# A change to a kernel

A Trainium2 kernel in raw Bass. Each change is traced through the code before it is run; then its result is given, and at the end why.

## The inputs

From the reference program:

~~~python
D_MODEL = 1024
BATCH = 1
SEQ = 256
DEPTH = 2
CHUNK = 64
D_MIX = D_MODEL
D_A = 3 * D_MIX // 8
A_BLOCK_DIM = 64
A_BLOCKS = D_A // A_BLOCK_DIM
CONV_WIDTH = 4
RG_C = 8.0
B_HEAD_DIM = 64
D_B = 3 * D_MIX // 8
B_HEADS = D_B // B_HEAD_DIM
Q_BLOCK = 128
D_C = D_MIX - D_A - D_B
C_GROUP = 16
C_GROUPS = D_C // C_GROUP
C_STATE = 64
N_IN = 2 * D_A + 3 * D_B + B_HEADS + D_C
D_FF = 2816
ALPHA = (2 * DEPTH) ** 0.25
BETA = (8 * DEPTH) ** -0.25
LN_EPS = 1e-5
RMS_EPS = 1e-6
kernel_name = "hybrid_rglru_fox_s5_macaron_deepnorm"
~~~

The reference program's inputs, by name, type and shape:

~~~text
x: float32 [1, 256, 1024]
ffn1_w_gate: float32 [2, 1024, 2816]
ffn1_w_up: float32 [2, 1024, 2816]
ffn1_w_down: float32 [2, 2816, 1024]
ln1_g: float32 [2, 1024]
ln1_b: float32 [2, 1024]
w_in: float32 [2, 1024, 2182]
conv_w: float32 [2, 4, 384]
conv_b: float32 [2, 384]
rg_w_a: float32 [2, 6, 64, 64]
rg_b_a: float32 [2, 384]
rg_w_x: float32 [2, 6, 64, 64]
rg_b_x: float32 [2, 384]
rg_lambda: float32 [2, 384]
fox_b_f: float32 [2, 6]
s5_a_re: float32 [2, 16, 64]
s5_a_im: float32 [2, 16, 64]
s5_log_dt: float32 [2, 16]
s5_b_re: float32 [2, 16, 64, 16]
s5_b_im: float32 [2, 16, 64, 16]
s5_c_re: float32 [2, 16, 16, 64]
s5_c_im: float32 [2, 16, 16, 64]
s5_d: float32 [2, 256]
s5_w_glu: float32 [2, 256, 256]
mix_norm_g: float32 [2, 1024]
w_out: float32 [2, 1024, 1024]
ln2_g: float32 [2, 1024]
ln2_b: float32 [2, 1024]
ffn2_w_gate: float32 [2, 1024, 2816]
ffn2_w_up: float32 [2, 1024, 2816]
ffn2_w_down: float32 [2, 2816, 1024]
ln3_g: float32 [2, 1024]
ln3_b: float32 [2, 1024]
~~~

## The kernel

This version passes the check below. Parts that the changes do not touch are left out, as marked.

~~~python
from contextlib import ExitStack
from collections import namedtuple
import math
import concourse.bass as bass
from concourse import mybir
ALU = mybir.AluOpType
ACT = mybir.ActivationFunctionType
F32 = mybir.dt.float32
F32R = mybir.dt.float32r
I32 = mybir.dt.int32
P = 128
DEPTH, SEQ, DM, DFF = 2, 256, 1024, 2816
KD = DM // P
TT = SEQ // P
# ... lines 15 to 19 left out
BLK = 4
NBLK = SEQ // BLK
CH = 2 * CGROUP
# ... lines 23 to 25 left out
PC = 256
PAIRS = DFF // PC
RING = 5
FFN_N = 3 * PAIRS
MIX_N = 13
LAYER_N = 2 * FFN_N + MIX_N
FFN_BASE = (0, FFN_N + MIX_N)
MIX_BASE = FFN_N
LEAD = 2
QK_PIECE = 5
def gate_pos(f, q):
    return FFN_BASE[f] + (0 if q == 0 else 3 * q - 1 if q < PAIRS - 1 else 3 * q - 2)
def up_pos(f, q):
    return gate_pos(f, q) + 1
def down_pos(f, q):
    return FFN_BASE[f] + (3 * q + 4 if q < PAIRS - 3 else FFN_N - PAIRS + q)
# ... lines 42 to 48 left out
VCOL, VW = 4 * DA, DB + HEADS
ZPIECES = [None, None, NIN - DC, 0, PC, None, None, None, 2 * PC]
WOUT_ROWS = [3 * PC, 0, PC, 2 * PC]
# ... lines 52 to 57 left out
NPAR = _at
# ... lines 59 to 68 left out
MATS = 6
# ... lines 70 to 73 left out
def trunk(nc, x, w, out):
    ctx = ExitStack()
    with ctx:
        ctx.enter_context(nc.allow_non_contiguous_dma(reason="small parameters"))
        def sb(name, shape, dt=F32):
            return ctx.enter_context(nc.sbuf_tensor(name, shape, dt))
        def shared(plain, rounded, shape):
            with nc.sbuf_tensor(plain, shape, F32) as first:
                pass
            return first, sb(rounded, shape, F32R)
        whi = sb("whi", [P, RING, 8 * PC], F32R)
        raw, wlo = shared("raw", "wlo", [P, RING, 8 * PC])
        xT = sb("xT", [P, KD, 2, SEQ], F32R)
        xT_hi, xT_lo = xT[:, :, 0, :], xT[:, :, 1, :]
        xT_f = sb("xT_f", [P, 2, 4, P])
        xtok = sb("xtok", [P, TT, DM])
        xn = sb("xn", [P, TT, DM])
# ... lines 91 to 97 stand in the diff
        ident = sb("ident", [P, P])
        mask = sb("mask", [P, SEQ])
        tri = sb("tri", [P, SEQ])
        ones = sb("ones", [P, 2])
        eps = sb("eps", [P, 2])
        gidx = sb("gidx", [P, 1], I32)
# ... lines 104 to 110 stand in the diff
        dec = sb("dec", [P, S5_TILES, NBLK])
        u4 = sb("u4", [P, S5_TILES, NBLK + 1])
        cpow = sb("cpow", [P, 2, S5_TILES, BLK + 1, CH])
# ... lines 114 to 129 left out
        flog = sb("flog", [P, TT, HEADS])
        fx = sb("fx", [P, 8, TT, HEADS])
        logf = sb("logf", [P, TT, HEADS])
# ... lines 133 to 136 left out
        gstd = sb("gstd", [P, 3, TT])
        grstd = sb("grstd", [P, 3, TT])
# ... lines 139 to 141 left out
        vv = mixbuf[:, 6:9, :].rearrange("p a n -> p (a n)").rearrange("p (t n) -> p t n", t=TT)
# ... lines 143 to 168 left out
        def head_rows(h):
            return slice(64 * (h % 2), 64 * (h % 2) + 64)
# ... lines 171 to 183 left out
        banks = ctx.enter_context(nc.psum_tensor("bank", [P, 8, 512], F32))
        bank = [banks[:, i, :] for i in range(8)]
        def sem(name):
            return ctx.enter_context(nc.semaphore(name))
        x_loaded = [sem(f"x_loaded{t}") for t in range(TT)]
# ... lines 189 to 193 left out
        parts_added = sem("parts_added")
        lo_done = sem("lo_done")
        pieces_used = sem("pieces_used")
# ... lines 197 to 203 left out
        b_turned = sem("b_turned")
        bst_ready = sem("bst_ready")
# ... lines 206 to 241 left out
        def used(L, pos):
            return L * LAYER_N + pos + 1
        def gate_sums_done(L, f, q):
            return 2 * ((PAIRS - 1) * (2 * L + f) + q) - 1
# ... lines 246 to 270 left out
        def proj_bank(g, q):
            return PROJ_BANKS[g][q]
        PROJ_BEFORE = {(1, 1): (0, 0), (2, 0): (0, 1), (2, 1): (0, 2), (1, 2): (0, 3), (1, 3): (1, 0), (2, 2): (1, 1)}
        PROJ_DONE = {(0, 0): 1, (0, 1): 2, (0, 2): 3, (1, 0): 4, (1, 1): 5, (2, 0): 6, (2, 1): 7, (1, 2): 8, (1, 3): 9,
                     (2, 2): 10}
        PROJ_ADDED = {(0, 0): 1, (0, 1): 2, (0, 2): 3, (0, 3): 4, (1, 0): 5, (1, 1): 6, (2, 0): 7, (2, 1): 8, (1, 2): 9,
# ... lines 277 to 279 left out
        def _(sp):
            rows_in = x[0].rearrange("(t p) n -> p t n", p=P)
            first = piece(raw, 0, 8, PC)
            for t in range(TT):
                sp.dma_start(xtok[:, t, :], rows_in[:, t, :]).then_inc(x_loaded[t], 16)
                sp.dma_start(first[:, 4 * t:4 * t + 4, :], gate_w[0][0, 0][:, 4 * t:4 * t + 4, :])\
                    .then_inc(raw_loaded[0] if t else half_loaded, 16)
            def load(n, src, k, width, cols=slice(None)):
                if n >= RING:
                    sp.wait_ge(pieces_used, n - RING + 1)
# ... lines 290 to 365 left out
            for t in range(TT):
                for h in range(2):
                    cols = slice(h * 512, (h + 1) * 512)
                    sp.wait_ge(out_ready, 2 * t + h + 1)
                    sp.dma_start(rows_out[:, t, cols], xtok[:, t, cols]).then_inc(stored, 16)
            sp.wait_ge(stored, 32 * TT)
        @block.gpsimd
        def _(pool):
# ... lines 374 to 398 left out
            for L in range(DEPTH):
# ... lines 400 to 407 left out
                def scale_rows(owner, n):
                    for t in range(TT):
                        pool.wait_ge(owner.xn_ready, 2 * (TT * n + t) + 2)
# ... lines 411 to 444 left out
                last = slice((BLK - 1) * CH, BLK * CH)
                tab(pool.memset(bpow[:, :, :, last], 0.0))
                for half in range(2):
                    rows = slice(64 * half, 64 * half + 64)
                    cols = slice(last.start + CGROUP * half, last.start + CGROUP * half + CGROUP)
                    tab(pool.tensor_tensor(bpow[rows, 0, :, cols], btmp[rows, 0], btmp[rows, 1], ALU.subtract),
                        settle=False)
                    tab(pool.tensor_tensor(bpow[rows, 1, :, cols], btmp[rows, 2], btmp[rows, 3], ALU.add),
                        settle=half == 1)
                ar, ai = spread(22, CH), spread(23, CH)
                def times_a(re, im, re_out, im_out, sign):
# ... lines 456 to 459 left out
                    tab(pool.tensor_tensor(re_out, ptmp[:, 0], ptmp[:, 1], ALU.subtract if sign > 0 else ALU.add),
                        settle=False)
# ... lines 462 to 530 left out
        def _(act):
# ... lines 532 to 537 left out
            for e in range(4):
# ... lines 539 to 541 left out
                if e == 1:
                    act.wait_ge(half_loaded, 16)
                    A.activation(whi[:, 0, 0:4 * PC], raw[:, 0, 0:4 * PC], ACT.Copy).then_inc(half_hi, 1)
            act.wait_ge(raw_loaded[0], 16)
            A.activation(whi[:, 0, 4 * PC:], raw[:, 0, 4 * PC:], ACT.Copy).then_inc(hi_done, 1)
            for L in range(DEPTH):
# ... lines 548 to 552 left out
                def silu_rows(f, t):
                    if t == 0:
                        act.wait_ge(ly.tok_ready, 2 * f + 1)
                    else:
                        act.wait_ge(pieces_used, used(L, gate_pos(f, 0)))
                    cols = slice(t * PC, (t + 1) * PC)
                    A.activation(silu[:, cols], bank[TOK_BANKS[t][0]][:, 0:PC], ACT.Silu).then_inc(ly.silu_done, 1)
                def silu_pair(f, q):
                    act.wait_ge(parts_added, gate_sums_done(L, f, q))
                    A.activation(silu, silu, ACT.Silu).then_inc(ly.silu_done, 1)
                def low_part(f, q, first, dst):
                    if first == 4:
                        act.wait_ge(pieces_used, used(L, gate_pos(f, q)))
                        act.wait_ge(ly.hid_done, silu_count(f, q - 1))
                    else:
                        act.wait_ge(pieces_used, used(L, up_pos(f, q)))
# ... lines 569 to 571 left out
                    A.activation(dst.rearrange("p (a n) -> p a n", a=2), banks[:, first:first + 2, SEQ:], ACT.Copy)\
                        .then_inc(low_copied, 1)
                def hidden_hi(f, q):
# ... lines 575 to 580 left out
                    if 2 <= q < PAIRS - 1:
                        act.wait_ge(pieces_used, used(L, down_pos(f, q - 2)))
# ... lines 583 to 588 left out
                def ffn(f):
# ... lines 590 to 595 left out
                    for q in range(1, PAIRS - 2):
# ... lines 597 to 603 left out
                        ahead(base + up_pos(f, q + 1))
                        up_part(f, q)
# ... lines 606 to 613 stand in the diff
                            ahead(base + down_pos(f, q))
                    ahead(base + gate_pos(f, PAIRS - 1))
                    ahead(base + up_pos(f, PAIRS - 1))
# ... lines 617 to 629 left out
                    ahead(base + FFN_BASE[f] + FFN_N)
                    ahead(base + FFN_BASE[f] + FFN_N + 1)
                def outputs_in():
                    act.wait_ge(c_turned, L + 1)
# ... lines 634 to 642 stand in the diff
                    act.wait_ge(k_summed, L + 1)
                    for g in range(4):
                        A.activation(ksb[:, g::4, :], bank[4][g * CH:(g + 1) * CH, 0:2 * P], ACT.Copy).then_inc(k_evac, 1)
# ... lines 646 to 653 left out
                def exponentials():
                    act.wait_ge(par_ready, L + 1)
                    A.activation(pq[:, 0, :], par[:, ROW["log_dt"]:ROW["log_dt"] + 8], ACT.Exp).then_inc(ly.par_a, 1)
                    A.activation(rg[:, 0, :], par[:, ROW["lam"]:ROW["lam"] + 3], ACT.Abs).then_inc(ly.par_a, 1)
# ... lines 658 to 664 left out
                def layer_norm(n):
                    def deviation(t):
                        act.wait_ge(ly.mv_ready, TT * n + t + 1)
                        A.activation(std[:, t:t + 1], mv[:, t, 1:2], ACT.Sqrt, bias=eps[:, 0:1]).then_inc(ly.std_ready, 1)
                    for t in range(TT):
# ... lines 670 to 673 left out
                                         bank[LN_BANKS[n][t][b]].rearrange("p (a n) -> p a n", a=4), ACT.Copy)\
                                .then_inc(ly.xT_hi_done, 1)
                if L == 0:
# ... lines 677 to 682 stand in the diff
                    if e % 2 == 0:
                        act.wait_ge(ly.z_half, e // 2 + 1)
                    else:
                        act.wait_ge(pieces_used, used(L, MIX_BASE + e // 2))
# ... lines 687 to 729 left out
                def out_hi(tile, src):
                    if tile >= ACT_TILES:
                        act.wait_ge(ly.ob_evac, tile - ACT_TILES + 1)
                    if tile > ACT_TILES:
                        act.wait_ge(pieces_used, used(L, MIX_BASE + 9))
# ... lines 735 to 738 left out
                def group_std(g, n):
                    act.wait_ge(ly.ss_ready, g + 1)
                    A.activation(gstd[:, g, :], bank[2][:, 0:TT], ACT.Sqrt, bias=eps[:, 1:2], scale=1.0 / n)\
# ... lines 742 to 837 left out
                else:
                    for t in range(TT):
                        act.wait_ge(ly.mv_ready, 2 * TT + t + 1)
# ... lines 841 to 843 left out
        def _(vec):
# ... lines 845 to 850 left out
            V.tensor_scalar(oddg[:, 0:1], oddg[:, 1:2], -1.0, 1.0, ALU.mult, ALU.add).then_inc(const_vec, 1)
# ... lines 852 to 866 left out
            for L in range(DEPTH):
# ... lines 868 to 872 left out
                def hidden_rows(f, t):
# ... lines 874 to 880 left out
                    else:
                        vec.wait_ge(pieces_used, used(L, up_pos(f, 0)))
# ... lines 883 to 885 left out
                def hidden(f, q):
                    both = hid.rearrange("p (a n) -> p a n", a=2)
                    vec.wait_ge(low_copied, up_sums_done(L, f, q))
                    V.tensor_tensor(both, banks[:, 6:8, 0:SEQ], both, ALU.add).then_inc(parts_added, 1)
                    vec.wait_ge(parts_added, up_sums_done(L, f, q))
                    vec.wait_ge(ly.silu_done, silu_count(f, q))
                    V.tensor_tensor(hid, silu, hid, ALU.mult).then_inc(ly.hid_done, 1)
                def gate_sums(f, q):
                    both = silu.rearrange("p (a n) -> p a n", a=2)
                    vec.wait_ge(low_copied, gate_sums_done(L, f, q))
                    V.tensor_tensor(both, banks[:, 4:6, 0:SEQ], both, ALU.add).then_inc(parts_added, 1)
                def hidden_lo(f, q):
                    vec.wait_ge(ly.hid_hi, PAIRS * f + q + 1)
                    hi, lo = hid_tiles(q)
# ... lines 900 to 956 left out
                def log1p_series(run, z, z2, acc):
                    for k in (13, 11, 9, 7, 5, 3):
                        run(V.scalar_tensor_tensor(acc, acc, 1.0 / k, z2, ALU.add, ALU.mult))
                    run(V.scalar_tensor_tensor(acc, acc, 1.0, z, ALU.add, ALU.mult))
# ... lines 961 to 963 left out
                re, im = par[:, ROW["a_re"]:ROW["a_re"] + 8], par[:, ROW["a_im"]:ROW["a_im"] + 8]
# ... lines 965 to 969 left out
                def skip_terms():
# ... lines 971 to 976 left out
                    V.tensor_tensor(ksb[:, :, 0:CH], ksb[:, :, 0:CH], dgd[0:CH, :, :], ALU.add).then_inc(k_diag, 1)
                def parameters_in():
                    vec.wait_ge(par_turned, L + 1)
                    V.tensor_copy(par[:, 0:NPAR], bank[5][:, 0:NPAR]).then_inc(par_ready, 1)
                def angles():
# ... lines 982 to 986 left out
                    step(V.tensor_scalar(q(5), q(2), 1.0 / (2 * math.pi), big, ALU.mult, ALU.add))
                    step(V.tensor_scalar(q(5), q(5), -big, None, ALU.add))
# ... lines 989 to 991 left out
                    for c in (c1, c2, c3):
                        step(V.scalar_tensor_tensor(q(2), q(5), -c, q(2), ALU.mult, ALU.add))
# ... lines 994 to 996 left out
                    step(V.tensor_scalar(q(7), q(7), -1.0, math.pi / 2, ALU.mult, ALU.add))
                    assert pv[0] == PAR_V_ANGLE, pv
                def softplus():
                    lam = par[:, ROW["lam"]:ROW["lam"] + 3]
# ... lines 1001 to 1003 left out
                    step(V.tensor_tensor(r(6), r(6), r(2), ALU.add))
                    step(V.tensor_scalar(r(13), r(6), RG_C, None, ALU.mult))
                    step(V.tensor_scalar(r(14), r(6), -RG_C, None, ALU.mult))
                def input_scales():
                    vec.wait_ge(ly.par_a, 7)
                    step(V.scalar_tensor_tensor(q(12), q(8), -2.0, q(8), ALU.mult, ALU.mult))
                    step(V.tensor_scalar(q(10), q(12), 1.0, None, ALU.add))
                    step(V.scalar_tensor_tensor(q(11), q(8), 2.0, q(9), ALU.mult, ALU.mult))
                    step(V.scalar_tensor_tensor(q(13), q(3), 1.0, q(4), ALU.add, ALU.mult))
                    step(V.tensor_tensor(q(13), q(13), q(10), ALU.mult))
                    step(V.tensor_tensor(q(13), q(13), q(12), ALU.add))
# ... lines 1015 to 1017 left out
                    step(V.tensor_tensor(q(15), q(15), q(16), ALU.add))
# ... lines 1019 to 1021 left out
                    step(V.tensor_tensor(q(16), q(16), q(17), ALU.add))
# ... lines 1023 to 1027 left out
                    assert pv[0] == PAR_V_DONE, pv
                def lnstep(ins):
                    ln[0] += 1
# ... lines 1031 to 1037 stand in the diff
                    for q in qs:
                        if g:
# ... lines 1040 to 1065 stand in the diff
                        vec.wait_ge(ly.mv_ready, TT * n + t + 1)
                        for h in range(2):
                            cols = slice(h * 512, (h + 1) * 512)
                            lnstep(V.scalar_tensor_tensor(xn[:, t, cols], xtok[:, t, cols], mv[:, t, 0:1],
                                                          lngb[:, 0, cols], ALU.subtract, ALU.mult))
                            if h == 0:
                                vec.wait_ge(ly.std_ready, TT * n + t + 1)
                                lnstep(V.reciprocal(rstd[:, t:t + 1], std[:, t:t + 1]))
                            settle()
                            V.scalar_tensor_tensor(xn[:, t, cols], xn[:, t, cols], rstd[:, t:t + 1],
                                                   lngb[:, 1, cols], ALU.mult, ALU.add).then_inc(ly.xn_ready, 1)
                    def finish(t):
                        vec.wait_ge(lngb_loaded, 96 * (L + 1))
                        vec.wait_ge(ly.mv_ready, TT * n + t + 1)
                        for h in range(2):
                            cols = slice(h * 512, (h + 1) * 512)
                            lnstep(V.scalar_tensor_tensor(xn[:, t, cols], xtok[:, t, cols], mv[:, t, 0:1],
                                                          lngb[:, 0, cols], ALU.subtract, ALU.mult))
                        vec.wait_ge(ly.std_ready, TT * n + t + 1)
                        lnstep(V.reciprocal(rstd[:, t:t + 1], std[:, t:t + 1]))
                        settle()
                        for h in range(2):
                            cols = slice(h * 512, (h + 1) * 512)
                            V.scalar_tensor_tensor(xtok[:, t, cols], xn[:, t, cols], rstd[:, t:t + 1],
# ... lines 1090 to 1096 stand in the diff
                            vec.wait_ge(ly.xT_hi_done, 2 * (TT * n + t) + b + 1)
                            rows = slice(4 * b, 4 * b + 4)
                            V.tensor_tensor(xT_lo[:, rows, tok],
                                            bank[LN_BANKS[n][t][b]].rearrange("p (a n) -> p a n", a=4),
                                            xT_hi[:, rows, tok].bitcast(F32), ALU.subtract)\
# ... lines 1102 to 1117 left out
                    if n == 0:
                        split_lo(base + FFN_N + 1)
                    elif n == 1:
                        proj_add(1, (2, 3))
# ... lines 1122 to 1134 left out
                def conv(f):
                    for k in range(1, 4):
# ... lines 1137 to 1140 left out
                        V.scalar_tensor_tensor(xa[:, f, :], ax[:, f, k:k + SEQ], prow("conv_w", 3 * k + f),
                                               xa[:, f, :], ALU.mult, ALU.add).then_inc(ly.conv_step, 1)
# ... lines 1143 to 1153 left out
                def s5_turn_back():
# ... lines 1155 to 1161 left out
                    s5step(V.tensor_tensor(gin[:, 0, :], s5_t[:, 0, :], s5_t[:, 3, :], ALU.add))
                    s5step(V.tensor_tensor(gin[:, 1, :], s5_t[:, 1, :], s5_t[:, 2, :], ALU.subtract))
                def s5_scans():
                    s5_done()
                    for r in range(2):
                        s5step(V.tensor_tensor_scan(s5_t[:, r, :], decay, gin[:, r, :], 0.0, ALU.mult, ALU.add))
                def s5_turn_on():
# ... lines 1169 to 1173 left out
                    s5step(V.tensor_tensor(s5_t[:, 1, :], s5_t[:, 3, :], gin[:, 0, :], ALU.add))
# ... lines 1175 to 1244 left out
                def out_lo(tile, src):
                    vec.wait_ge(ly.o_hi, tile + 1)
                    g = {0: 6, 1: 7}.get(tile, tile - 2)
                    hi, lo = out_tile(tile)
                    V.scalar_tensor_tensor(lo, src, prow("mix_g", g), hi.bitcast(F32), ALU.mult, ALU.subtract)\
                        .then_inc(ly.o_lo, 1)
                def group_rstd(g):
                    vec.wait_ge(ly.gstd_done, g + 1)
                    V.reciprocal(grstd[:, g, :], gstd[:, g, :]).then_inc(ly.grstd_done, 1)
# ... lines 1254 to 1316 left out
        def _(pe):
            T = nc.tensor
            def mm3(out, a_hi, a_lo, b_hi, b_lo, first, last):
                T.matmul(out, a_hi, b_hi, start=first, stop=False)
                T.matmul(out, a_hi, b_lo, start=False, stop=False)
                return T.matmul(out, a_lo, b_hi, start=False, stop=last)
# ... lines 1323 to 1331 left out
            for L in range(DEPTH):
                ly, prev = of_layer[L], of_layer[L - 1] if L else None
                base = L * LAYER_N
                def features(n, bnk, second=None):
                    pe.wait_ge(lo_done, n + 1)
                    hi, lo = piece(whi, n, 8, PC), piece(wlo, n, 8, PC)
                    for ft in range(2):
                        if ft and second:
                            pe.wait_ge(*second)
                        c = slice(ft * P, (ft + 1) * P)
                        for k in range(KD):
                            T.matmul(bank[bnk + ft][:, :], hi[:, k, c], xT[:, k, :, :].rearrange("p a n -> p (a n)"),
                                     start=k == 0, stop=False)
                        for k in range(KD):
                            ins = T.matmul(bank[bnk + ft][:, 0:SEQ], lo[:, k, c], xT_hi[:, k, :], start=False,
                                           stop=k == KD - 1)
                    ins.then_inc(pieces_used, 1)
                def rows(n, t, bnk, part=range(KD)):
# ... lines 1350 to 1353 left out
                    hi, lo = piece(whi, n, 8, PC), piece(wlo, n, 8, PC)
                    tok = slice(t * P, (t + 1) * P)
                    for k in part:
                        if (n, t, k) == (0, 0, 4):
                            pe.wait_ge(lo_done, 1)
                        ins = mm3(bank[bnk][:, 0:PC], xT_hi[:, k, tok], xT_lo[:, k, tok], hi[:, k, :], lo[:, k, :],
                                  k == 0, k == KD - 1)
                    return ins
                def first_pair(f):
# ... lines 1363 to 1370 left out
                    if L == 0 and f == 0:
                        rows_ready(1)
                        rows(g, 1, TOK_BANKS[1][0]).then_inc(pieces_used, 1)
                        rows(u, 0, TOK_BANKS[0][1]).then_inc(ly.tok_ready, 1)
                    else:
# ... lines 1376 to 1382 left out
                        rows(g, 1, TOK_BANKS[1][0]).then_inc(pieces_used, 1)
                    pe.wait_ge(ly.silu_done, f * (PAIRS + 1) + 1)
                    rows(u, 1, TOK_BANKS[1][1]).then_inc(pieces_used, 1)
                def turn_hidden(f):
                    pe.wait_ge(ly.hid_done, f * (PAIRS + 1) + 2)
                    for t in range(TT):
                        for ft in range(2):
                            ins = turn(bank[7][:, ft * SEQ + t * P:ft * SEQ + (t + 1) * P],
                                       hid[:, t * PC + ft * P:t * PC + (ft + 1) * P])
                    ins.then_inc(ly.hid_turned, 1)
                def gate(f, q):
# ... lines 1394 to 1396 left out
                    else:
                        pe.wait_ge(parts_added, gate_sums_done(L, f, q - 1))
                        features(base + gate_pos(f, q), 4, (par_ready, L + 1) if f == 0 and q == 2 else None)
                def up(f, q):
# ... lines 1401 to 1403 left out
                    else:
                        pe.wait_ge(parts_added, up_sums_done(L, f, q - 1))
                        features(base + up_pos(f, q), 6)
                def down(f, q):
                    n = base + down_pos(f, q)
                    pe.wait_ge(ly.hid_lo, PAIRS * f + q + 1)
                    pe.wait_ge(lo_done, n + 1)
                    for t in range(TT):
# ... lines 1412 to 1425 stand in the diff
                    pe.wait_ge(parts_added, gate_sums_done(L, 0, 2))
                    for r in range(2):
                        for q in range(2):
# ... lines 1429 to 1438 stand in the diff
                def responses():
# ... lines 1440 to 1446 stand in the diff
                                ins = T.matmul(bank[4][g * CH:(g + 1) * CH, n * P:(n + 1) * P],
                                               bpow[:, r, i, (BLK - 1) * CH:],
# ... lines 1449 to 1451 left out
                def ffn(f):
# ... lines 1453 to 1456 left out
                    if f == 0:
                        pe.wait_ge(dt_spread, L + 1)
                        pe.wait_ge(parts_added, gate_sums_done(L, 0, 1))
# ... lines 1460 to 1464 left out
                        outputs_turned()
                    down(f, 1)
# ... lines 1467 to 1478 stand in the diff
                    if f == 0:
                        pe.wait_ge(k_evac, 4 * L + 4)
# ... lines 1481 to 1483 left out
                    ends = (PAIRS - 3, PAIRS - 2, PAIRS - 1)
                    for q in ends:
                        pe.wait_ge(ly.hid_lo, PAIRS * f + q + 1)
                        pe.wait_ge(lo_done, base + down_pos(f, q) + 1)
                        for h in range(2):
                            ins = down_rows(f, q, 0, h)
                            if q == PAIRS - 1:
                                ins.then_inc(ly.y_ready, 1)
                    for h in range(2):
                        ins = down_rows(f, ends[0], 1, h)
                    ins.then_inc(pieces_used, 1)
                    turned = f == 0 or L < DEPTH - 1
                    down_rows(f, ends[1], 1, 0)
                    if turned:
                        turn_rows(ly, 2 * f, 0, 0)
                    down_rows(f, ends[2], 1, 0).then_inc(ly.y_ready, 1)
# ... lines 1500 to 1506 stand in the diff
                        pe.wait_ge(ly.hid_done, (PAIRS + 1) * (n // 2 + 1))
                        if n == 0:
                            pe.wait_ge(k_evac, 4 * L + 4)
                    for k in range(4):
                        ins = turn(bank[LN_BANKS[n][t][b]][:, k * P:(k + 1) * P],
                                   xn[:, t, (4 * b + k) * P:(4 * b + k + 1) * P])
# ... lines 1513 to 1518 stand in the diff
                    n0, h = base + MIX_BASE + e // 2, e % 2
                    pe.wait_ge(lo_done, n0 + 1)
                    z_free(e)
                    c = slice(h * P, (h + 1) * P)
                    if e in V_EVENTS:
                        hi, lo = piece(whi, n0, 4, VW), piece(wlo, n0, 4, VW)
                        k0 = 4 * (e // 2)
                        for k in part:
                            ins = mm3(bank[z_bank(e)][:, 0:VW], xT_hi[:, k0 + k, c], xT_lo[:, k0 + k, c], hi[:, k, :],
                                      lo[:, k, :], k0 + k == 0, k0 + k == KD - 1)
                        if part[-1] == 3:
                            ins.then_inc(ly.z_half if h == 0 else pieces_used, 1)
                        return
                    hi, lo = piece(whi, n0, 8, PC), piece(wlo, n0, 8, PC)
                    for k in part:
                        ins = mm3(bank[z_bank(e)][:, z_cols(e)], hi[:, k, c], lo[:, k, c], xT_hi[:, k, :],
                                  xT_lo[:, k, :], k == 0, k == KD - 1)
                    if part[-1] == KD - 1:
                        ins.then_inc(ly.z_half if h == 0 else pieces_used, 1)
# ... lines 1538 to 1545 left out
                def s5_outputs():
                    pe.wait_ge(ly.s5_v, S5_V_DONE)
                    pe.wait_ge(kst_ready, 4 * L + 4)
                    for i in range(S5_TILES):
                        dst, j = bank[2][:, i * NBLK:(i + 1) * NBLK], slice(i * NBLK, (i + 1) * NBLK)
# ... lines 1551 to 1590 left out
                def values(*heads):
# ... lines 1592 to 1595 left out
                    for part in range(3):
                        for h in heads:
                            rows = slice(64 * (h % 2), 64 * (h % 2) + 64)
                            col = slice(P, SEQ) if part else slice(0, P)
                            ins = T.matmul(bank[5][rows, col], vv[:, part // 2, 64 * h:64 * h + 64],
                                           probT[h % 2][:, part * P:(part + 1) * P], start=part < 2, stop=part != 1)
                            if part == 2:
# ... lines 1603 to 1610 left out
                def square_sums(g, n, tiles_before):
# ... lines 1612 to 1616 left out
                    for t in range(TT):
# ... lines 1618 to 1621 left out
                def proj_free(g, q):
                    if (g, q) == (0, 0):
                        pe.wait_ge(ly.gate_sig, 6)
                    elif g == 0 and q < 3:
                        pe.wait_ge(ly.z_evac, 14 + q)
                    elif (g, q) in ((0, 3), (1, 0)):
                        pe.wait_ge(ly.l_done, 2 * HEADS)
                    elif (g, q) == (2, 3):
# ... lines 1630 to 1643 stand in the diff
                        proj_free(0, q)
                        proj_part(0, q, 0, True, False)
                        proj_part(0, q, 1, False, True).then_inc(ly.proj_ready if q < 3 else pieces_used, 1)
                def project_rg(t):
                    q0, q1 = 2 * t, 2 * t + 1
                    for tile in (2, 3):
                        for q in (q0, q1):
                            if tile == 2:
                                proj_free(1, q)
                            ins = proj_part(1, q, tile, tile == 2, False)
                    if t == 1:
                        ins.then_inc(pieces_used, 1)
                    for q in (q0, q1):
                        proj_part(1, q, 4, False, True).then_inc(ly.proj_ready, 1)
                def project_attention(t):
                    q0, q1 = 2 * t, 2 * t + 1
                    for q in (q0, q1):
                        proj_free(2, q)
                        ins = proj_part(2, q, 5, True, False)
                    if t == 1:
                        ins.then_inc(pieces_used, 1)
# ... lines 1665 to 1677 stand in the diff
                z_event(1, range(4))
                z_event(3, range(4))
                z_event(4)
# ... lines 1681 to 1742 left out
~~~

## The check

Each version is built for the chip and then run in the instruction-level simulator with its race detector on. The run must end, and the outputs must be finite and agree with the reference within bounds. A version can fail by a data race, a semaphore race, a deadlock, NaN or inf, wrong values, a read of memory that it has not written, or a refusal by the build. The simulator fills memory that was never written with NaN and refuses most reads of bytes that still belong to an earlier tile.

## Change 1, to the kernel above

~~~diff
--- before.py
+++ after.py
@@ -91,7 +91,7 @@
         lngb = sb("lngb", [P, 2, DM])
         act_hi = sb("act_hi", [P, ACT_TILES, SEQ], F32R)
         act_lo = sb("act_lo", [P, ACT_TILES, SEQ], F32R)
-        bn = sb("bn", [P, TT, 2, 6])
+        bn = sb("bn", [P, TT, 4, 6])
         mv = sb("mv", [P, TT, 2])
         std = sb("std", [P, TT])
         rstd = sb("rstd", [P, TT])
@@ -104,7 +104,7 @@
         gbit = sb("gbit", [P, 1], I32)
         oddg = sb("oddg", [P, 2])
         parR = sb("parR", [P, P])
-        par = sb("par", [P, P])
+        par = sb("par", [P, NPAR])
         dtrow = sb("dtrow", [P, 2])
         ct = sb("ct", [P, S5_TILES, NBLK])
         st = sb("st", [P, S5_TILES, NBLK])
@@ -606,8 +606,8 @@
                         if q == 2 and f == 0:
                             outputs_in()
                         hidden_hi(f, q)
-                        if f == 0 and MATS <= q < MATS + 2:
-                            inputs_in(2 * (q - MATS))
+                        if f == 0 and q == MATS:
+                            inputs_in((2, 3), 0)
                         elif f == 0 and q == MATS + 2:
                             responses_in()
                         if q < PAIRS - 3:
@@ -634,9 +634,9 @@
                     for r in range(2):
                         A.activation(cpow[:, r, :, 0, :], bank[5][:, r * SEQ:(r + 1) * SEQ], ACT.Copy)\
                             .then_inc(cpow_ready, 1)
-                def inputs_in(first):
-                    for n in (first, first + 1):
-                        act.wait_ge(b_turned, 4 * L + n + 1)
+                def inputs_in(which, turned):
+                    for k, n in enumerate(which):
+                        act.wait_ge(b_turned, 4 * L + turned + k + 1)
                         A.activation(bst[:, n // 2, 4 * (n % 2):4 * (n % 2) + 4, :], bank[4 + n % 2][:, :], ACT.Copy)\
                             .then_inc(bst_ready, 1)
                 def responses_in():
@@ -677,6 +677,7 @@
                     split_hi(1)
                 ffn(0)
                 layer_norm(0)
+                inputs_in((0, 1), 2)
                 def ahead_mix(m):
                     split_hi(base + MIX_BASE + m + LEAD)
                 def z_wait(e):
@@ -1031,7 +1032,7 @@
                     ins.then_inc(ly.ln_v, 1)
                 def settle():
                     vec.wait_ge(ly.ln_v, ln[0])
-                def proj_add(g, qs):
+                def proj_add(g, qs, part=slice(0, 512)):
                     vec.wait_ge(ly.grstd_done, g + 1)
                     if g == 0:
                         vec.wait_ge(ly.xtok_step, XTOK_SCALED[1])
@@ -1040,26 +1041,36 @@
                             vec.wait_ge(ly.proj_evac, PROJ_ADDED[g - 1, q])
                         if (g, q) in PROJ_DONE:
                             vec.wait_ge(ly.proj_ready, PROJ_DONE[g, q])
+                        elif part.stop == PC:
+                            vec.wait_ge(ly.proj_ready, PROJ_DONE[2, 2] + 1)
                         else:
                             vec.wait_ge(pieces_used, used(L, MIX_BASE + (9 if g == 0 else 12)))
-                        xs = xtok[:, q // 2, (q % 2) * 512:(q % 2 + 1) * 512]
-                        V.scalar_tensor_tensor(xs, bank[proj_bank(g, q)][:, :], grstd[:, g, q // 2:q // 2 + 1], xs,
+                        xs = xtok[:, q // 2, (q % 2) * 512 + part.start:(q % 2) * 512 + part.stop]
+                        V.scalar_tensor_tensor(xs, bank[proj_bank(g, q)][:, part], grstd[:, g, q // 2:q // 2 + 1], xs,
                                                ALU.mult, ALU.add).then_inc(ly.proj_evac, 1)
                 def layer_norm(n):
                     f = n // 2
                     def residual(t, h):
-                        xs = xtok[:, t, h * 512:(h + 1) * 512]
-                        if n == 1:
-                            proj_add(2, (2 * t + h,))
-                            vec.wait_ge(ly.proj_evac, PROJ_ADDED[2, 2 * t + h])
-                        else:
-                            if (t, h) < (1, 1):
-                                vec.wait_ge(ly.y_ready, 3 * f + 2 * t + h + 1)
+                        last = (t, h) == (1, 1)
+                        for half, part in enumerate((slice(0, PC), slice(PC, 512)) if last else (slice(0, 512),)):
+                            xs = xtok[:, t, h * 512 + part.start:h * 512 + part.stop]
+                            if n == 1:
+                                proj_add(2, (2 * t + h,), part)
+                                vec.wait_ge(ly.proj_evac, PROJ_ADDED[2, 2 * t + h] + half)
                             else:
-                                vec.wait_ge(pieces_used, used(L, FFN_BASE[f] + FFN_N - 1))
-                            lnstep(V.scalar_tensor_tensor(xs, bank[2 * t + h][:, :], 0.5, xs, ALU.mult, ALU.add))
-                            settle()
-                        lnstep(V.bn_stats(bn[:, t, h, :], xs))
+                                if half:
+                                    vec.wait_ge(pieces_used, used(L, FFN_BASE[f] + FFN_N - 1))
+                                else:
+                                    vec.wait_ge(ly.y_ready, 4 * f + 2 * t + h + 1)
+                                lnstep(V.scalar_tensor_tensor(xs, bank[2 * t + h][:, part], 0.5, xs, ALU.mult, ALU.add))
+                                settle()
+                            if t == 0:
+                                lnstep(V.bn_stats(bn[:, t, h, :], xs))
+                            elif last:
+                                lnstep(V.bn_stats(bn[:, t, 2 + half, :], xs))
+                            else:
+                                for b in range(2):
+                                    lnstep(V.bn_stats(bn[:, t, b, :], xtok[:, t, b * PC:(b + 1) * PC]))
                     def normalise(t):
                         statistics(t)
                         vec.wait_ge(lngb_loaded, 96 * L + 32 * (n + 1))
@@ -1090,7 +1101,7 @@
                                                    lngb[:, 1, cols], ALU.mult, ALU.add).then_inc(out_ready, 1)
                     def statistics(t):
                         settle()
-                        V.bn_aggr(mv[:, t, :], bn[:, t, :, :].rearrange("p a b -> p (a b)")).then_inc(ly.mv_ready, 1)
+                        V.bn_aggr(mv[:, t, :], bn[:, t, 0:2 + 2 * t, :].rearrange("p a b -> p (a b)")).then_inc(ly.mv_ready, 1)
                     def lower_rows(t):
                         tok = slice(t * P, (t + 1) * P)
                         for b in range(2):
@@ -1412,14 +1423,14 @@
                         for h in range(2):
                             ins = down_rows(f, q, t, h)
                     ins.then_inc(pieces_used, 1)
-                def down_rows(f, q, t, h):
+                def down_rows(f, q, t, h, part=slice(0, 512)):
                     n = base + down_pos(f, q)
                     hi, lo = piece(whi, n, 2, DM), piece(wlo, n, 2, DM)
                     a_hi, a_lo = hid_tiles(q)
-                    tok, col = slice(t * P, (t + 1) * P), slice(h * 512, (h + 1) * 512)
+                    tok, col = slice(t * P, (t + 1) * P), slice(h * 512 + part.start, h * 512 + part.stop)
                     for k in range(2):
-                        ins = mm3(bank[2 * t + h][:, :], a_hi[:, k, tok], a_lo[:, k, tok], hi[:, k, col], lo[:, k, col],
-                                  q == 0 and k == 0, q == PAIRS - 1 and k == 1)
+                        ins = mm3(bank[2 * t + h][:, part], a_hi[:, k, tok], a_lo[:, k, tok], hi[:, k, col], lo[:, k, col],
+                                  q == 0 and k == 0, q == PAIRS - 1 and k == 1 and part.stop == 512)
                     return ins
                 def outputs_turned():
                     pe.wait_ge(ly.tab_step, TAB_C)
@@ -1429,10 +1440,9 @@
                             ins = turn(bank[5][:, (2 * r + q) * P:(2 * r + q + 1) * P],
                                        cexp[:, q, r, :, :].rearrange("p a b -> p (a b)"))
                     ins.then_inc(c_turned, 1)
-                def inputs_turned(first):
+                def inputs_turned(which):
                     pe.wait_ge(ly.tab_step, TAB_B)
-                    pe.wait_ge(parts_added, gate_sums_done(L, 0, MATS + first // 2))
-                    for n in (first, first + 1):
+                    for n in which:
                         for i in range(4):
                             ins = turn(bank[4 + n % 2][:, i * P:(i + 1) * P], bpow[:, n // 2, 4 * (n % 2) + i, :])
                         ins.then_inc(b_turned, 1)
@@ -1440,7 +1450,6 @@
                     pe.wait_ge(ly.tab_step, TAB_CPOW)
                     pe.wait_ge(parts_added, gate_sums_done(L, 0, MATS + 2))
                     for n in range(2):
-                        pe.wait_ge(bst_ready, 4 * L + n + 3)
                         for r in range(2):
                             for g in range(4):
                                 i = 4 * n + g
@@ -1467,12 +1476,13 @@
                     for q in range(3, PAIRS - 2):
                         if f == 0 and q == 3:
                             pe.wait_ge(cpow_ready, 2 * L + 2)
-                        elif f == 0 and q in (MATS + 1, MATS + 2):
-                            pe.wait_ge(bst_ready, 4 * L + 2 * (q - MATS))
+                        elif f == 0 and q == MATS + 1:
+                            pe.wait_ge(bst_ready, 4 * L + 2)
                         gate(f, q)
                         up(f, q)
-                        if f == 0 and MATS <= q < MATS + 2:
-                            inputs_turned(2 * (q - MATS))
+                        if f == 0 and q == MATS:
+                            pe.wait_ge(parts_added, gate_sums_done(L, 0, MATS))
+                            inputs_turned((2, 3))
                         elif f == 0 and q == MATS + 2:
                             responses()
                         down(f, q - 1)
@@ -1500,7 +1510,8 @@
                     if turned:
                         turn_rows(ly, 2 * f, 0, 1)
                     down_rows(f, ends[1], 1, 1).then_inc(pieces_used, 1)
-                    down_rows(f, ends[2], 1, 1).then_inc(pieces_used, 1)
+                    down_rows(f, ends[2], 1, 1, slice(0, PC)).then_inc(ly.y_ready, 1)
+                    down_rows(f, ends[2], 1, 1, slice(PC, 512)).then_inc(pieces_used, 1)
                 def turn_rows(ly, n, t, b):
                     pe.wait_ge(ly.xn_ready, 2 * (TT * n + t) + b + 1)
                     if t == 0 and b == 0 and n != 1:
@@ -1513,6 +1524,8 @@
                     ins.then_inc(ly.xT_turned, 1)
                 ffn(0)
                 def z_free(e):
+                    if e == 4:
+                        pe.wait_ge(bst_ready, 4 * L + 4)
                     if e >= 6:
                         pe.wait_ge(ly.z_evac, {6: 2, 7: 4}.get(e, e - 3))
                 def z_event(e, part=range(KD)):
@@ -1630,14 +1643,15 @@
                         pe.wait_ge(ly.gstd_done, 3)
                     else:
                         pe.wait_ge(ly.proj_evac, PROJ_ADDED[PROJ_BEFORE[g, q]])
-                def proj_part(g, q, tile, first, last):
+                def proj_part(g, q, tile, first, last, part=slice(0, 512)):
                     n, half = base + MIX_BASE + 9 + tile // 2, tile % 2
                     pe.wait_ge(ly.o_lo, tile + 1)
                     pe.wait_ge(lo_done, n + 1)
                     hi, lo = piece(whi, n, 2, DM), piece(wlo, n, 2, DM)
-                    tok, col = slice((q // 2) * P, (q // 2 + 1) * P), slice((q % 2) * 512, (q % 2 + 1) * 512)
+                    tok = slice((q // 2) * P, (q // 2 + 1) * P)
+                    col = slice((q % 2) * 512 + part.start, (q % 2) * 512 + part.stop)
                     a_hi, a_lo = out_tile(tile)
-                    return mm3(bank[proj_bank(g, q)][:, :], a_hi[:, tok], a_lo[:, tok], hi[:, half, col],
+                    return mm3(bank[proj_bank(g, q)][:, part], a_hi[:, tok], a_lo[:, tok], hi[:, half, col],
                                lo[:, half, col], first, last)
                 def project_s5(qs):
                     for q in qs:
@@ -1665,13 +1679,17 @@
                         turn_rows(ly, 1, 0, 0)
                         turn_rows(ly, 1, 0, 1)
                     for q in (q0, q1):
-                        proj_part(2, q, 6, False, False)
-                        proj_part(2, q, 7, False, True).then_inc(ly.proj_ready if q < 3 else pieces_used, 1)
+                        for part in (slice(0, PC), slice(PC, 512)) if q == 3 else (slice(0, 512),):
+                            proj_part(2, q, 6, False, False, part)
+                            ins = proj_part(2, q, 7, False, part.stop == 512, part)
+                            ins.then_inc(pieces_used if q == 3 and part.start else ly.proj_ready, 1)
                 pe.wait_ge(ly.xT_lo_done, 2)
                 z_event(0, range(4))
                 z_event(2, range(0, 2))
+                inputs_turned((0,))
                 turn_rows(ly, 0, 1, 0)
                 z_event(2, range(2, 3))
+                inputs_turned((1,))
                 turn_rows(ly, 0, 1, 1)
                 z_event(2, range(3, 4))
                 pe.wait_ge(ly.xT_lo_done, 4)
~~~

### Trace

1. The hunks, in order.
- `bn` goes from `[P, TT, 2, 6]` to `[P, TT, 4, 6]`, adding 96 bytes per partition. `par` narrows from 128 columns to `NPAR`.
- ACT `inputs_in` now takes `(2, 3), 0` at q == MATS and `(0, 1), 2` after `layer_norm(0)`. It touches banks 4 and 5, `b_turned`, `bst`, `bst_ready`.
- `proj_add` takes a column `part`; `residual` splits (1, 1) into two halves. They touch `proj_ready`, `proj_evac`, `y_ready`, `bn`. `statistics` aggregates `0:2 + 2 * t`.
- PE `down_rows` takes `part`. `inputs_turned` loses its `parts_added` wait, which moves to the caller. `responses` loses `bst_ready`. The gate wait stays only at MATS + 1.
- The last `down_rows` becomes two calls: `y_ready`, then `pieces_used`.
- `z_free(4)` gains `bst_ready >= 4L + 4`. `proj_part` takes `part`, and q == 3 of attention is issued as two halves. `inputs_turned((0,))` and `((1,))` move among the z events.

2. Space and `par`. The printed write is `V.tensor_copy(par[:, 0:NPAR], bank[5][:, 0:NPAR])`, which fills the narrower tensor exactly. The printed readers index by `ROW[...]`. The ROW table is left out, so its extent cannot be listed here. Growth from `bn` is at most 96 bytes, before what `par` gives back.

3. `b_turned` and `bst_ready`. In layer L, `inputs_turned((2, 3))` raises `b_turned` to 4L+1 and 4L+2. ACT waits 4L+0+0+1 and 4L+0+1+1, reading bank 4 for n=2 and bank 5 for n=3, which matches `bank[4 + n % 2]`. Later n=0 raises it to 4L+3 and n=1 to 4L+4, and ACT waits for those with `turned` = 2. For L=1 the numbers are 5, 6, 7, 8. The counts agree.

4. Removed waits in `responses`. It writes bank 4 at q = MATS + 2. The bank's n=2 content is evacuated before `gate(f, MATS + 1)`, since PE waits `bst_ready >= 4L + 2` there. PE issues `responses` after that wait, and it also waits `gate_sums_done(L, 0, MATS + 2)`. The later n=0 and n=1 transposes are not yet written. The removed waits are covered.

5. Does the late n=0 transpose overwrite something in bank 4? The FFN's last readers precede the `hid_done` wait in `turn_rows(ly, 0, 0, 0)`, and `k_evac >= 4L + 4` is waited there too. If t=0 of the layer norm used bank 4, `pe.wait_ge(ly.xT_lo_done, 2)` puts its readers before the transpose. `LN_BANKS` for t=1 and `z_bank` are left out; a clash there cannot be shown or excluded. `z_event(4)` waits for all four evacuations.

6. Could ACT and PE block each other? ACT finishes `layer_norm(0)` before reading n=0 and n=1. PE issues both transposes and both `turn_rows(ly, 0, 1, b)` without waiting on `bst_ready`; its first such wait is at e=4. ACT therefore gets its inputs. `bpow` is now read later, and pool's guard for rewriting it is in omitted lines. No cycle appears.

7. Statistics. For t=0, two `bn_stats` over 512 elements fill slots 0 and 1, and `bn[:, 0, 0:2]` is aggregated. For t=1, (1, 0) fills slots 0 and 1 from columns 0:256 and 256:512, while (1, 1) fills slots 2 and 3 from 512:768 and 768:1024. `0:2 + 2 * t` is 0:4, all written with equal counts of 256. `settle()` or the `proj_evac` wait precedes each read of `xtok`, and `statistics` settles before `bn_aggr`.

8. `y_ready`. Each FFN now increments four times: (0,0), (0,1), (1,0) and the first half of (1,1). DVE waits 4f+1, 4f+2, 4f+3, 4f+4; for f=1 that is 5 to 8. The second half waits on `pieces_used`. These counts are right.

9. `proj_ready` and `proj_evac`. `PROJ_DONE[2, 2]` is 10, and the first half of (2, 3) makes 11, which is what DVE waits. With (2, 3) as the last addition, half 0 waits its `PROJ_ADDED` value and half 1 one more, one increment per half. The final entries of that table are left out.

10. Accumulation flags in the halves. For `down_rows(f, ends[2], 1, 1, slice(0, PC))` q is PAIRS-1, so `first` is false and the written bits set by earlier pairs stay. Columns 0:256 receive k=0 and k=1, then columns 256:512 do. No `start` clears the bank in between. In attention, tile 5 starts the whole bank once, and tiles 6 and 7 add to each half. The sums would be right.

11. What do the other engines do with that bank meanwhile? PE issues
`down_rows(f, ends[2], 1, 1, slice(0, PC)).then_inc(ly.y_ready, 1)` and, with nothing between,
`down_rows(f, ends[2], 1, 1, slice(PC, 512)).then_inc(pieces_used, 1)`. Both write bank 2*1+1 = 3. DVE waits `y_ready >= 4` at f=0 and executes `V.scalar_tensor_tensor(xs, bank[2 * t + h][:, part], ...)`, reading bank 3 columns 0:256 on all 128 partitions. The bytes are disjoint from PE's columns 256:512, but bank and all four quadrants are the same.

12. Is there a line that orders them? PE's second half has no wait on a DVE semaphore, and DVE's first half does not wait on `pieces_used`; only `if half:` does. The second half is two k steps of three matmuls, six matmuls of 256 columns, issued as the increment fires. The DVE read is released by the same increment. In "PSUM — Partial Sum Buffer" the Trainium skill says that a TensorE write and a VectorE read in one bank and quadrant at once raise `PSUM_COLLISION`, disjoint columns included, and it asks for semaphores by bank and quadrant. Before the change DVE made this (1, 1) read of bank 3 only after `pieces_used` covered the full bank.

13. The overlap is the purpose of the split. DVE can still be busy with (1, 0) when `y_ready` reaches 4, which could hide an overlap on one schedule. PE has six 512-column matmuls of `ends[1]` and six of 256 columns after the (1, 0) increment, while DVE has one add and two `bn_stats` for (1, 0), plus any omitted work. DVE arriving in time is likely, though not proved.

14. Attention repeats it. After tile 7 on 0:256 raises `proj_ready` to 11, PE writes 256:512 of `bank[proj_bank(2, 3)]` while DVE may read 0:256 of it. No line separates these either.

15. Weighing. Counters, moved transposes and statistics hold on the printed lines. The unordered PE write and DVE read inside one bank arises first in bank 3, at the end of layer 0's first FFN, and again in attention. Arithmetic would remain correct if the check compares only bytes, which is the main uncertainty. The forecast is a PSUM bank conflict.

Verdict before the run: it fails with a data race (chance of passing: 36 in 100).

### Result

The version failed with a data race.

~~~text
PsumBankConflict: PSUM bank conflict (core 0): DVE READ(bank) and the earlier PE WRITE(bank) both use PSUM bank 3, partitions 0-31, and nothing orders them: the earlier instruction is PE instruction #1063 and engine DVE is only synchronized with PE instructions through #1057.
Prior Instruction I-5042 :  PE Matmult out=[dt.float32@bank_set+1792:[[4096, 128], [1, 256]]] in=[dt.float32r@whi_set+5888:[[10240, 128], [1, 256]], dt.float32r@gin_r_set+384:[[1024, 128], [1, 128]]] start_tensor_calc=False stop_tensor_calc=True tile_size=(128, 128) tile_position=(0, 0)  update:S[pieces_used]++1
Current Instruction I-2525 : DVE TensorScalarPtr wait:S[y_ready0]>=4 out=[dt.float32@xtok_set+1536:[[2048, 128], [1, 256]]] in=[dt.float32@bank_set+1536:[[4096, 128], [1, 256]], 0.5, dt.float32@xtok_set+1536:[[2048, 128], [1, 256]]] op0=AluOpType.mult reverse0=False op1=AluOpType.add reverse1=False apply_transpose=False is_tensor_scalar_addr=False is_scalar_tensor_tensor=True is_tensor_tensor_scan=False negate_second_output=False  update:S[ln_v0]++1
~~~

## Trying a fix

Steps 11 and 12 found this fault. PE #1063, I-5042, writes bank 3 columns 256:512 and raises `pieces_used`; DVE I-2525 waits only for `y_ready0` >= 4 and reads columns 0:256, ordered after PE #1057 alone. Step 14's attention read needs the same full-bank wait.

~~~diff
--- before.py
+++ after.py
@@ -1042,6 +1042,4 @@
                         if (g, q) in PROJ_DONE:
                             vec.wait_ge(ly.proj_ready, PROJ_DONE[g, q])
-                        elif part.stop == PC:
-                            vec.wait_ge(ly.proj_ready, PROJ_DONE[2, 2] + 1)
                         else:
                             vec.wait_ge(pieces_used, used(L, MIX_BASE + (9 if g == 0 else 12)))
@@ -1059,5 +1057,5 @@
                                 vec.wait_ge(ly.proj_evac, PROJ_ADDED[2, 2 * t + h] + half)
                             else:
-                                if half:
+                                if last:
                                     vec.wait_ge(pieces_used, used(L, FFN_BASE[f] + FFN_N - 1))
                                 else:
~~~

Both halves of the last add now wait for the `pieces_used` count raised by PE's final matmul in that bank, in the FFN and in attention. The extra `y_ready` and `proj_ready` increments stay, so no later count moves. The split adds, the four statistics and the moved transposes remain. The main risk is a second fault around `LN_BANKS` or `z_bank`, whose lines are left out, or around the later `bpow` reads. Chance of passing: 82 in 100.

The patched version passed the check.

The run confirms that both halves of the last add may follow PE's final write in the bank; the patched version was not run on a chip. The patch cures the fault and gives up the early start: DVE's first half no longer overlaps PE's second. The 4th `y_ready` increment of an FFN and `proj_ready` 11 now release nothing at once. The attention hunk was not tested alone. The split adds and moved transposes stay.

## Why change 1 failed

The rule, from the Trainium skill's page "PSUM — Partial Sum Buffer", is that two engines' accesses to PSUM must be ordered by bank and quadrant, not by bytes. In the first kernel the full-width add of (1, 1) waited for the count that the last full-width `down_rows` raised, and that protected the bank.

The fault matters on a chip as well: the page measured a collision error, status 1004, for a TensorE write beside a VectorE access even at disjoint columns, and colliding reads mostly return wrong data. Whether this pair overlaps in time there was not run.

The trace in hindsight. Steps 11 and 12 decided it.

Step 13 is incomplete where it says "PE has six 512-column matmuls of `ends[1]` and six of 256 columns after the (1, 0) increment". Where `turned` holds, as it does for f=0, `turn_rows(ly, 2 * f, 0, 1)` also stands there, with its `xn_ready` wait and four transposes. Its "likely" was a guess on timing.

The doubt in step 15 is settled: the check objects to disjoint bytes in one bank. The second place, step 14, was not run unmended; the patched version orders it by `pieces_used` as well.

Steps 2, 5, 6 and 9 leaned on left-out lines. The moved transposes, the `bst_ready` waits and the split counts stand in the patched version, so the simulator accepts them.

To carry over. When a PSUM result is split by columns so that a reader starts on the first part early, check whether the producer still writes the same bank and quadrants after the increment that releases the reader, without first waiting for that reader. Disjoint columns are no protection.
